# A change to a kernel

A Trainium2 kernel in raw Bass. Each change is traced through the code before it is run; then its result is given, and at the end why.

## The inputs

From the reference program:

~~~python
D_MODEL = 1024
BATCH = 1
SEQ = 1024
DEPTH = 2
GRID_W = 64
CTX_LEN = 256
N_MIXERS = 2
POS_BASE = 10000.0
EPS = 1e-6
CONV_WIDTH = 31
CONV_PAD = CONV_WIDTH // 2
GLA_HEADS = 4
GLA_KEY_DIM = D_MODEL // 2
GLA_VAL_DIM = D_MODEL
GLA_HEAD_K = GLA_KEY_DIM // GLA_HEADS
GLA_HEAD_V = GLA_VAL_DIM // GLA_HEADS
GLA_GATE_RANK = 16
GLA_GATE_NORM = 16.0
GLA_CHUNK = 64
GLA_IN_DIM = 2 * GLA_KEY_DIM + 2 * GLA_VAL_DIM + 2 * GLA_GATE_RANK
MOE_GROUPS = 4
MOE_PER_GROUP = 8
MOE_EXPERTS = MOE_GROUPS * MOE_PER_GROUP
MOE_TOP_K = 2
MOE_FF = D_MODEL // 2
MOE_BLOCK = 128
N_CONV_LAYERS = (DEPTH + 1) // 2
N_GLA_LAYERS = DEPTH // 2
kernel_name = 'hybrid_conv_gla_hmoe_prefix_dit'
_drawn_inputs = setup_inputs
def setup_inputs(seed: int = 0) -> dict:
    key = jax.random.key(seed)
    ks = iter(jax.random.split(key, 32))
    nrm = lambda shape, scale: jax.random.normal(next(ks), shape, jnp.float32) * scale
    d, l, lc, lg = D_MODEL, DEPTH, N_CONV_LAYERS, N_GLA_LAYERS
    e, f = MOE_EXPERTS, MOE_FF
    return {
        'x': nrm((BATCH, SEQ, d), 1.0),
        'c': nrm((BATCH, d), 1.0),
        'ctx': nrm((BATCH, CTX_LEN, d), 1.0),
        'c_ctx': nrm((d,), 1.0),
        'ada_w': nrm((l, d, 6 * d), 0.5 * d ** -0.5),
        'ada_b': nrm((l, 6 * d), 0.01),
        'norm_g': 1.0 + nrm((l, 2, d), 0.01),
        'final_g': 1.0 + nrm((d,), 0.01),
        'conv_pw1_w': nrm((lc, d, 2 * d), d ** -0.5),
        'conv_pw1_b': nrm((lc, 2 * d), 0.01),
        'conv_dw_w': nrm((lc, CONV_WIDTH, d), CONV_WIDTH ** -0.5),
        'conv_dw_b': nrm((lc, d), 0.01),
        'conv_ln_g': 1.0 + nrm((lc, d), 0.01),
        'conv_ln_b': nrm((lc, d), 0.01),
        'conv_pw2_w': nrm((lc, d, d), d ** -0.5),
        'conv_pw2_b': nrm((lc, d), 0.01),
        'gla_w_in': nrm((lg, d, GLA_IN_DIM), d ** -0.5),
        'gla_gk_up': nrm((lg, 2, GLA_GATE_RANK, GLA_KEY_DIM), GLA_GATE_RANK ** -0.5),
        'gla_gk_b': nrm((lg, 2, GLA_KEY_DIM), 0.1),
        'gla_head_g': 1.0 + nrm((lg, GLA_VAL_DIM), 0.01),
        'gla_w_o': nrm((lg, GLA_VAL_DIM, d), GLA_VAL_DIM ** -0.5),
        'moe_wg': nrm((l, d, MOE_GROUPS), d ** -0.5),
        'moe_bg': nrm((l, MOE_GROUPS), 0.01),
        'moe_wr': nrm((l, d, e), d ** -0.5),
        'moe_br': nrm((l, e), 0.01),
        'moe_w1': nrm((l, e, d, f), d ** -0.5),
        'moe_w3': nrm((l, e, d, f), d ** -0.5),
        'moe_w2': nrm((l, e, f, d), f ** -0.5),
    }
def setup_inputs(seed=0):
    import zlib
    import numpy as np
    out = dict(_drawn_inputs(seed))
    spreads = {}
    factors = {'ctx': 4.592,
     'c_ctx': 6.733,
     'ada_b': 3.537,
     'norm_g': 5.117,
     'final_g': 5.743,
     'conv_pw1_b': 8.0,
     'conv_dw_b': 8.0,
     'conv_ln_g': 8.0,
     'conv_ln_b': 8.0,
     'conv_pw2_b': 8.0,
     'gla_gk_b': 5.562,
     'gla_head_g': 8.0,
     'moe_bg': 6.245,
     'moe_br': 7.661}
    for name, (base, spread) in spreads.items():
        noise = np.random.default_rng([zlib.crc32(name.encode()), seed]).standard_normal(out[name].shape)
        drawn = base * np.exp(spread * noise) if base else spread * noise
        out[name] = __import__('jax').numpy.asarray(drawn.astype(out[name].dtype))
    for name, factor in factors.items():
        out[name] = (out[name] * factor).astype(out[name].dtype)
    return out
~~~

## The kernel

This version passes the check below. Parts that the changes do not touch are left out, as marked.

~~~python
import concourse.bass as bass
from concourse import mybir
import numpy as np
from contextlib import ExitStack
F32 = mybir.dt.float32
F32R = mybir.dt.float32r
I32 = mybir.dt.int32
U32 = mybir.dt.uint32
ACT = mybir.ActivationFunctionType
ALU = mybir.AluOpType
AX = mybir.AxisListType
ds = bass.ds
P = 128
D = 1024
KC = D // P
SEQ, CTX_LEN, GRID_W = 1024, 256, 64
TOK = SEQ + CTX_LEN
TILES = TOK // P
CTX_TILES = CTX_LEN // P
N = 512
EPS = 1e-6
TAPS, PAD = 31, 15
HEADS, DK, DV, CHUNK, RANK = 4, 128, 256, 64, 16
GLA_IN = 2 * HEADS * DK + 2 * HEADS * DV + 2 * RANK
GROUPS, PER_GROUP, EXPERTS, FF, BLK = 4, 8, 32, 512, 128
LAT, CTX = 0, 1
SH1, SC1, G1, SH2, SC2, G2 = range(6)
STREAMS = [(CTX, 0, CTX_TILES // 2, 0), (LAT, CTX_TILES, (TILES - CTX_TILES) // 2, CTX_TILES // 2)]
LAT_STREAMS = [(LAT, CTX_TILES, 1, 0), (LAT, CTX_TILES + 2, (TILES - CTX_TILES) // 2 - 1, 1)]
# ... lines 30 to 35 left out
class Phase:
    POOL_DMA = ("stored", "h_stored", "o_stored", "gathered")
    pool_dma = []
    def __init__(self, nc, ctx, name):
        self.pool_used = 0
        self.nc, self.ctx, self.name, self.sems = nc, ctx, name, {}
    def sb(self, name, shape, dt=F32):
        return self.ctx.enter_context(self.nc.sbuf_tensor(f"{self.name}_{name}", shape, dt))
    def ps(self, name, shape, dt=F32):
        return self.ctx.enter_context(self.nc.psum_tensor(f"{self.name}_{name}", shape, dt))
    def sem(self, name):
        if name not in self.sems and name.rstrip("01234567") in self.POOL_DMA:
            if self.pool_used == len(self.pool_dma):
                self.pool_dma.append(self.nc.alloc_semaphore(f"pool_dma{self.pool_used}"))
            self.sems[name] = self.pool_dma[self.pool_used]
            self.pool_used += 1
        if name not in self.sems:
            self.sems[name] = self.ctx.enter_context(self.nc.semaphore(f"{self.name}_{name}"))
        return self.sems[name]
    def close(self):
        numbers = sorted(sem.num for sem in self.sems.values())
        with self.nc.Block() as block:
            @block.gpsimd
            def _(pool):
                for sem in self.pool_dma[:self.pool_used]:
                    pool.dma_reset(range(sem.num, sem.num + 1))
# ... lines 62 to 66 left out
def chain(ph, eng, name):
    done = [0]
    def link(ins):
        done[0] += 1
        ins.then_inc(ph.sem(name), 1)
        eng.wait_ge(ph.sem(name), done[0])
    return link
def product3(pe, out, xh, xl, wh, wl, start, stop):
    pe.matmul(out, xh, wh, start=start, stop=False)
    pe.matmul(out, xh, wl, start=False, stop=False)
    return pe.matmul(out, xl, wh, start=False, stop=stop)
class Split:
# ... lines 79 to 84 stand in the diff
        s = ph.sem
        rows = (SH1, SC1)
        craw = ph.sb("craw", [P, 2, KC])
        w = [ph.sb(f"w{m}", [P, KC, D]) for m in rows]
        row = ph.sb("row", [2, len(rows), D])
# ... lines 90 to 92 left out
        pos_row = [ph.sb(f"pos_row{b}", [P, N]) for b in range(4)]
        pos_col = ph.sb("pos_col", [P, N])
        lat_tiles = TILES - CTX_TILES
        with nc.Block() as block:
            @block.sync
            def _(sp):
                for k, src in enumerate((d.c[0, :], d.c_ctx)):
                    sp.dma_start(craw[:, k, :], src.rearrange("(p k) -> p k", k=KC)).then_inc(s("c_loaded"), 16)
                for m in rows:
                    for h in range(2):
                        cols = slice(h * N, (h + 1) * N)
                        sp.dma_start(w[m][:, :, cols], d.ada_w[0, :, m * D + h * N:m * D + (h + 1) * N]
                                     .rearrange("(p k) n -> p k n", k=KC)).then_inc(s(f"w_loaded{m}{h}"), 16)
# ... lines 106 to 112 left out
                for k, stream in enumerate((LAT, CTX)):
                    sp.dma_start(d.mods[0, stream, 0:len(rows), :], row[k:k + 1, :, :]).then_inc(s("mods_stored"), 16)
# ... lines 115 to 118 left out
            def _(act):
# ... lines 120 to 122 left out
                act.dma_start(d.xs[0:CTX_LEN, :], d.ctx[0, :, :]).then_inc(s("ctx_copied"), 16)
                for h in range(P // GRID_W):
                    act.dma_start(pos_col[h * GRID_W:(h + 1) * GRID_W, :], d.pos_col).then_inc(s("col_loaded"), 16)
                for t in range(lat_tiles):
# ... lines 127 to 129 left out
                    act.dma_start(xin[b][:, :], d.x[0, t * P:(t + 1) * P, :]).then_inc(s(f"x_loaded{b}"), 16)
                    for h in range(P // GRID_W):
                        r = t * (P // GRID_W) + h
                        act.dma_start(pos_row[b][h * GRID_W:(h + 1) * GRID_W, :],
                                      d.pos_row[r, :].partition_broadcast(GRID_W)).then_inc(s(f"x_loaded{b}"), 16)
                act.wait_ge(s("ctx_copied"), 16)
            @block.tensor
            def _(pe):
                pe.wait_ge(s("c_ready"), 1)
                for m in rows:
                    for h in range(2):
                        pe.wait_ge(s(f"w_loaded{m}{h}"), 16)
# ... lines 142 to 146 left out
            def _(dve):
                dve.wait_ge(s("col_loaded"), 32)
                for t in range(lat_tiles):
                    b = t % 4
                    dve.wait_ge(s(f"x_loaded{b}"), 48 * (t // 4 + 1))
                    for half, table in ((0, pos_row[b]), (1, pos_col)):
                        cols = slice(half * N, (half + 1) * N)
# ... lines 154 to 156 left out
                for m in rows:
                    dve.wait_ge(s("acc_ready"), m + 1)
                    dve.tensor_tensor(row[:, m, :], acc[m][0:2, :], bias[:, m, :], ALU.add).then_inc(s("rows_done"), 1)
        ph.close()
def norm_stage(ph, nc, d, layer, which, streams, ht, hd):
# ... lines 162 to 171 left out
    pt = [ph.ps(f"pt{b}", [P, KC, P]) for b in range(2)]
    sh_row, sc_row = (SH1, SC1) if which == 0 else (SH2, SC2)
    total = sum(pairs for _, _, pairs, _ in streams)
    def sync(sp):
        for st, t0, pairs, before in streams:
            with sp.Fori(0, pairs) as i:
                for b in range(2):
                    row = (i * 2 + (t0 + b)) * P
# ... lines 180 to 182 left out
    def pool(pl):
        if hd is None:
            return
        for st, t0, pairs, before in streams:
            with pl.Fori(0, pairs) as i:
                for b in range(2):
                    row = (i * 2 + (t0 + b)) * P
# ... lines 190 to 193 left out
    def scalar(act):
        for st in (LAT, CTX):
# ... lines 196 to 208 left out
        def high(b, n, tile):
            act.wait_ge(s(f"t_ready{b}"), n)
            act.activation(ht.hi[:, :, ds(tile * P, P)], pt[b][:, :, :], ACT.Copy).then_inc(s(f"ht_hi{b}"), 1)
        for st, t0, pairs, before in streams:
# ... lines 213 to 220 left out
    def vector(dve):
        dve.memset(eps[:, :], EPS).then_inc(s("eps_set"), 1)
        dve.wait_ge(s("tables"), 96)
        for st in (LAT, CTX):
# ... lines 225 to 239 left out
        def low(b, n, tile):
            dve.wait_ge(s(f"ht_hi{b}"), n)
            dve.tensor_tensor(ht.lo[:, :, ds(tile * P, P)], pt[b][:, :, :],
                              ht.hi[:, :, ds(tile * P, P)].bitcast(F32), ALU.subtract).then_inc(s(f"ht_lo{b}"), 1)
        for st, t0, pairs, before in streams:
# ... lines 245 to 254 left out
        for st, t0, pairs, before in streams:
# ... lines 256 to 267 left out
        ph = Phase(nc, ctx, f"norm{layer}{which}")
# ... lines 269 to 277 left out
def conv_taps(nc, d, ht, vt, vecs, cs):
    with ExitStack() as ctx:
        ph = Phase(nc, ctx, "taps")
        s = ph.sem
        raw = [ph.sb(f"raw{b}", [P, KC, 2, P]) for b in range(2)]
# ... lines 283 to 297 left out
        pairs = KC // 2
        with nc.Block() as block:
            @block.sync
            def _(sp):
# ... lines 302 to 307 left out
                def load(b, i):
                    for h in range(2):
                        src = d.pw1_w[:, ds((i * 2 + b) * P + h * D, P)].rearrange("(k p) n -> p k n", p=P)
                        sp.dma_start(raw[b][:, :, h, :], src).then_inc(s(f"w_loaded{b}"), 16)
# ... lines 312 to 340 left out
            def _(pool):
                for b in range(2):
                    pool.memset(u[b][:, :], 0.0).then_inc(s("u_zero"), 1)
                def low(b, i):
                    pool.wait_ge(s(f"w_hi{b}"), i + 1)
                    pool.tensor_tensor(w.lo[:, :, :, :], raw[b][:, :, :, :], w.hi[:, :, :, :].bitcast(F32),
                                       ALU.subtract).then_inc(s(f"w_lo{b}"), 1)
# ... lines 348 to 408 left out
            def _(act):
                act.preload_act_table(ACT.Sigmoid)
                def high(b, i, first):
                    act.wait_ge(s(f"w_loaded{b}"), i * 32 + 32)
                    if not (first and b == 0):
                        act.wait_ge(s(f"z_ready2{1 - b}"), i + b)
                    act.activation(w.hi[:, :, :, :], raw[b][:, :, :, :], ACT.Copy).then_inc(s(f"w_hi{b}"), 1)
                def take_units(b, i, first):
                    for j, unit in enumerate(ADA_UNITS):
# ... lines 418 to 423 left out
                        act.activation(ada_sum[:, :], ada_acc[0:2, :], ACT.Copy).then_inc(s("ada_taken"), 1)
# ... lines 425 to 437 left out
                with act.Fori(1, pairs) as i:
# ... lines 439 to 441 left out
                    high(1, i, False)
# ... lines 443 to 446 left out
            def _(dve):
# ... lines 448 to 451 left out
                def chunk(b, i):
                    n = i + 1
                    dve.tensor_copy(vec[b][:, :], vecs[:, ds(i * 2 + b, 1), :].rearrange("p o v -> p (o v)"))\
                        .then_inc(s(f"vec_ready{b}"), 1)
                    dve.wait_ge(s(f"vec_ready{b}"), n)
                    for g, (t0, m, c0) in enumerate(CONV_GROUPS):
# ... lines 458 to 463 stand in the diff
                    dve.tensor_scalar(acc[1][:, :], u[b][:, 1:1 + CONV_OUT], vec[b][:, 1:2], None, ALU.mult)\
                        .then_inc(s(f"tap1{b}"), 1)
                    for k in range(2, TAPS):
                        q = k % 2
                        dve.wait_ge(s(f"tap{q}{b}"), i * len(range(q, TAPS, 2)) + k // 2)
                        dve.scalar_tensor_tensor(acc[q][:, :], u[b][:, k:k + CONV_OUT], vec[b][:, k:k + 1],
                                                 acc[q][:, :], ALU.mult, ALU.add).then_inc(s(f"tap{q}{b}"), 1)
                    for q in range(2):
                        dve.wait_ge(s(f"tap{q}{b}"), n * len(range(q, TAPS, 2)))
                    dve.tensor_tensor(vt[:, ds(i * 2 + b, 1), :].rearrange("p o n -> p (o n)"), acc[0][:, :],
                                      acc[1][:, :], ALU.add).then_inc(s("taps_summed"), 1)
# ... lines 475 to 481 left out
AHEAD = [(CTX, 0, 1, 0, None), (LAT, CTX_TILES, 1, 1, CTX), (LAT, CTX_TILES + 2, TILES // 2 - 2, 2, LAT)]
def conv_out(nc, d, vt, vecs):
# ... lines 484 to 491 stand in the diff
        eps = ph.sb("eps", [P, 1])
        dev = [ph.sb(f"dev{b}", [P, KC, P]) for b in range(2)]
# ... lines 494 to 496 left out
        act_t = [Split(nc, ctx, f"pw2_act{b}", [P, KC, P]) for b in range(2)]
        x = [ph.sb(f"x{b}", [P, D]) for b in range(2)]
        y = [ph.sb(f"y{b}", [P, D]) for b in range(2)]
        mean = [ph.ps(f"mean{b}", [P, N]) for b in range(2)]
        var = [ph.ps(f"var{b}", [P, N]) for b in range(2)]
        py = [ph.ps(f"py{b}", [P, D]) for b in range(2)]
        def vcol(i, b, t0):
            return (i * 2 + (t0 + b)) * P + (0 if t0 < CTX_TILES else GAP - PAD - CTX_LEN)
        with nc.Block() as block:
            @block.sync
            def _(sp):
                sp.dma_start(mean_w[:, :], d.mean_w).then_inc(s("tables"), 16)
# ... lines 509 to 518 stand in the diff
                            if before:
                                sp.wait_ge(s(f"stored{b}"), (i + before) * 16)
                            sp.dma_start(x[b][:, :], d.xs[ds((i * 2 + (t0 + b)) * P, P), :])\
# ... lines 522 to 531 stand in the diff
                            pool.wait_ge(s(f"x_ready{b}"), i + (before + 1))
                            pool.dma_start(d.xs[ds((i * 2 + (t0 + b)) * P, P), :], x[b][:, :])\
                                .then_inc(s(f"stored{b}"), 16)
                for b in range(2):
                    pool.wait_ge(s(f"stored{b}"), 16 * (TILES // 2))
            @block.tensor
            def _(pe):
                def average(what, b, i, t0):
                    for k in range(KC):
                        if what == "mean":
                            out, src = mean[b], vt[:, k, ds(vcol(i, b, t0), P)]
# ... lines 543 to 546 left out
                def product(b, n, before):
                    pe.wait_ge(s(f"act_lo{b}"), n)
                    if before:
                        pe.wait_ge(s(f"biased{b}"), n - 1)
                    for h in range(2):
                        for k in range(KC):
                            cols = slice(h * N, (h + 1) * N)
                            last = product3(pe, py[b][:, cols], act_t[b].hi[:, k, :], act_t[b].lo[:, k, :],
                                            w.hi[:, k, cols], w.lo[:, k, cols], k == 0, k == KC - 1)
                    last.then_inc(s(f"y_ready{b}"), 1)
                pe.wait_ge(s("tables"), 64)
                for st, t0, pairs, before, prev in AHEAD:
                    with pe.Fori(0, pairs) as i:
                        n = i + (before + 1)
                        for b in range(2):
                            if before:
# ... lines 563 to 569 stand in the diff
                            pe.wait_ge(s(f"sq_ready{b}"), n)
                            if before:
                                pe.wait_ge(s(f"root_ready{b}"), n - 1)
                            average("var", b, i, t0)
                        if before:
                            product(1, n - 1, before - 1)
                for b in range(2):
# ... lines 577 to 585 stand in the diff
                        n = i + (before + 1)
                        for b in range(2):
                            act.wait_ge(s(f"dev_ready{b}"), n)
# ... lines 589 to 604 left out
                        for b in range(2):
                            act.wait_ge(s(f"act_ready{b}"), n)
                            if before:
                                act.wait_ge(s(f"y_ready{b}"), n - 1)
                            act.activation(act_t[b].hi[:, :, :], sq[b][:, :, :], ACT.Copy).then_inc(s(f"act_hi{b}"), 1)
            @block.vector
            def _(dve):
                def low(b, n):
                    dve.wait_ge(s(f"act_hi{b}"), n)
                    dve.tensor_tensor(act_t[b].lo[:, :, :], sq[b][:, :, :], act_t[b].hi[:, :, :].bitcast(F32),
                                      ALU.subtract).then_inc(s(f"act_lo{b}"), 1)
                def add(b, n, st):
                    dve.wait_ge(s(f"y_ready{b}"), n)
                    dve.tensor_tensor(y[b][:, :], py[b][:, :], bias[:, :], ALU.add).then_inc(s(f"biased{b}"), 1)
                    dve.wait_ge(s(f"biased{b}"), n)
                    dve.tensor_tensor(y[b][:, :], y[b][:, :], gate[:, st, :], ALU.mult).then_inc(s(f"gated{b}"), 1)
                    dve.wait_ge(s(f"gated{b}"), n)
# ... lines 622 to 627 stand in the diff
                        n = i + (before + 1)
                        for b in range(2):
                            dve.wait_ge(s(f"mean_ready{b}"), n)
                            if before:
                                dve.wait_ge(s(f"act_ready{b}"), n - 1)
                            dve.tensor_tensor(dev[b][:, :, :], vt[:, :, ds(vcol(i, b, t0), P)],
                                              mean[b][:, 0:P].unsqueeze(1).to_broadcast([P, KC, P]), ALU.subtract)\
                                .then_inc(s(f"dev_ready{b}"), 1)
                        if before:
                            add(0, n - 1, prev)
                        for b in range(2):
# ... lines 639 to 641 left out
                            dve.tensor_tensor(dev[b][:, :, :], dev[b][:, :, :],
                                              rstd[:, b:b + 1, :].to_broadcast([P, KC, P]), ALU.mult)\
# ... lines 644 to 651 left out
def route(nc, d, layer, streams, ht, plan):
    t0 = streams[0][1]
# ... lines 654 to 656 left out
    with ExitStack() as ctx:
        ph = Phase(nc, ctx, f"route{layer}")
        s = ph.sem
        raw = ph.sb("raw", [P, KC, width])
# ... lines 661 to 663 left out
        before = ph.sb("before", [P, P])
# ... lines 665 to 695 left out
        pt = ph.ps("pt", [P, nt, width])
# ... lines 697 to 842 left out
class Plan:
    def __init__(self, nc, ctx, layer, tiles):
        self.blocks = 2 * tiles + EXPERTS
        self.fewest = 2 * tiles
        def sb(name, shape, dt):
            return ctx.enter_context(nc.sbuf_tensor(f"plan{layer}_{name}", shape, dt))
        self.slot = sb("slot", [P, 2, tiles], I32)
        self.weight = sb("weight", [P, 2, tiles], F32)
        self.token = sb("token", [P, self.blocks + 1], I32)
        self.block = sb("block", [1, self.blocks + 2], I32)
        self.fresh = sb("fresh", [1, self.blocks], I32)
def experts(nc, d, layer, plan):
    FC = FF // P
    nb = plan.blocks
    with ExitStack() as ctx:
        ph = Phase(nc, ctx, f"moe{layer}")
        s = ph.sem
        shapes = {"w1": [P, KC, FF], "w3": [P, KC, FF], "w2": [P, FC, D]}
        raw = {m: ph.sb(f"{m}_raw", sh) for m, sh in shapes.items()}
        hi = {m: ph.sb(f"{m}_hi", sh, F32R) for m, sh in shapes.items()}
        lo = {m: ph.sb(f"{m}_lo", sh, F32R) for m, sh in shapes.items()}
        half = {m: sh[1] // 2 for m, sh in shapes.items()}
        dram = {"w1": d.w1, "w3": d.w3, "w2": d.w2}
# ... lines 866 to 880 left out
        py = ph.ps("py", [P, D])
        MATS = ("w1", "w3", "w2")
        def blocks(eng, body, tail=None, otherwise=None):
# ... lines 884 to 903 left out
        with nc.Block() as block:
# ... lines 905 to 952 left out
            def _(pe):
# ... lines 954 to 958 left out
                def out_product(n, before, least):
# ... lines 960 to 962 left out
                    for h in range(2):
                        pe.wait_ge(s(f"w2_lo{h}"), n)
                        for c in range(2):
                            for k in range(h * half["w2"], (h + 1) * half["w2"]):
                                cols = slice(c * N, (c + 1) * N)
# ... lines 968 to 996 left out
                def high(m, n, before, least):
                    for h in range(2):
                        cut = slice(h * half[m], (h + 1) * half[m])
                        act.wait_ge(s(f"{m}_raw{h}"), n * 16)
                        if h == 0 and least:
                            act.wait_ge(s(f"{m}_done"), before)
                        act.activation(hi[m][:, cut, :], raw[m][:, cut, :], ACT.Copy).then_inc(s(f"{m}_hi{h}"), 1)
# ... lines 1004 to 1045 left out
                def low(m, n):
                    for h in range(2):
                        cut = slice(h * half[m], (h + 1) * half[m])
                        dve.wait_ge(s(f"{m}_hi{h}"), n)
                        dve.tensor_tensor(lo[m][:, cut, :], raw[m][:, cut, :], hi[m][:, cut, :].bitcast(F32),
                                          ALU.subtract).then_inc(s(f"{m}_lo{h}"), 1)
# ... lines 1052 to 1088 left out
    t0 = streams[0][1]
    with ExitStack() as ctx:
        ph = Phase(nc, ctx, f"comb{layer}")
# ... lines 1092 to 1101 left out
        total = sum(p for _, _, p, _ in streams)
# ... lines 1103 to 1188 left out
LAT_TILES = TILES - CTX_TILES
# ... lines 1190 to 1196 left out
        ph = Phase(nc, ctx, "glav")
        s = ph.sem
        raw = ph.sb("raw", [P, KC, N])
# ... lines 1200 to 1207 left out
                def load(g):
                    c0 = QK + g * N
                    if g:
                        sp.wait_ge(s("w_lo"), g)
                    sp.dma_start(raw[:, :, :], d.w_in[:, c0:c0 + N].rearrange("(k p) n -> p k n", p=P))\
                        .then_inc(s("w_loaded"), 16)
# ... lines 1214 to 1241 left out
                def high(g):
                    act.wait_ge(s("w_loaded"), 16 * (g + 1))
                    if g >= 2:
                        act.wait_ge(s("acc_ready"), starts[g - 1])
                    act.activation(w[g % 2].hi[:, :, :], raw[:, :, :], ACT.Copy).then_inc(s("w_hi"), 1)
# ... lines 1247 to 1262 left out
def gla_keys(nc, d, ht, qk, cum):
    with ExitStack() as ctx:
        ph = Phase(nc, ctx, "glak")
        s = ph.sem
        raw = ph.sb("raw", [P, KC, P])
# ... lines 1268 to 1270 left out
        low = [ph.sb(f"low{r}", [RANK + 1, TOK]) for r in range(2)]
# ... lines 1272 to 1279 left out
        pairs = chunks // 2
        units = [(t, r) for t in range(TILES) for r in range(2)]
        with nc.Block() as block:
# ... lines 1283 to 1290 left out
                def load(b, i):
                    sp.dma_start(raw[:, :, :], d.w_in[:, ds((i * 2 + b) * P, P)].rearrange("(k p) n -> p k n", p=P))\
                        .then_inc(s(f"w_loaded{b}"), 16)
# ... lines 1294 to 1351 left out
            def _(act):
# ... lines 1353 to 1361 left out
                def high(b, i, first):
                    act.wait_ge(s(f"w_loaded{b}"), i * 16 + 16)
                    if not first:
                        act.wait_ge(s(f"qk_summed2{b}"), i)
                    act.activation(w[b].hi[:, :, :], raw[:, :, :], ACT.Copy).then_inc(s(f"w_hi{b}"), 1)
# ... lines 1367 to 1422 left out
def gla_scan(nc, d, qk, cum):
    with ExitStack() as ctx:
        ph = Phase(nc, ctx, "scan")
# ... lines 1426 to 1442 left out
        def after(eng, what, r, b, n, first, per=1):
# ... lines 1444 to 1449 left out
        with nc.Block() as block:
# ... lines 1451 to 1465 left out
            def _(pool):
# ... lines 1467 to 1469 left out
                for st, ta, tb, pairs, before in SCAN:
                    if st == CTX:
                        continue
                    with pool.Fori(0, pairs) as i:
                        for b in range(2):
                            for r in range(2):
                                row = (tile(i, b, r, ta, tb) - CTX_TILES) * P
# ... lines 1477 to 1547 left out
            def _(act):
                act.preload_act_table(ACT.Exp)
                for st, ta, tb, pairs, before in SCAN:
                    with act.Fori(0, pairs) as i:
                        n, first = i + (before + 1), before == 0
                        m, first_lat = i + before, before == 1
                        for b in range(2):
# ... lines 1555 to 1569 left out
                            for r in range(2):
                                act.wait_ge(s(f"turned{r}{b}"), n)
                                after(act, "pds1", r, b, n, first, 2)
                                act.activation(kst[r][:, :, :], pkst[:, :, :], ACT.Copy).then_inc(s(f"kst{r}{b}"), 1)
# ... lines 1574 to 1580 left out
            def _(dve):
# ... lines 1582 to 1585 left out
                for st, ta, tb, pairs, before in SCAN:
                    with dve.Fori(0, pairs) as i:
                        n, first = i + (before + 1), before == 0
                        m, first_lat = i + before, before == 1
                        for b in range(2):
                            for r in range(2):
# ... lines 1592 to 1595 left out
                                dve.tensor_tensor(chunks(t_["cl"][r][:, :, :]),
                                                  cv[:, :, :, LAST[r]:LAST[r] + 1].to_broadcast(shape), cv,
                                                  ALU.subtract).then_inc(s(f"cl{r}{b}"), 1)
                                if st == LAT:
                                    after(dve, "ek", r, b, m, first_lat)
                                    dve.tensor_tensor(chunks(t_["cr"][r][:, :, :]), cv,
                                                      cv[:, :, :, REF[r]:REF[r] + 1].to_broadcast(shape),
                                                      ALU.subtract).then_inc(s(f"cr{r}{b}"), 1)
# ... lines 1604 to 1634 left out
                            for j in range(2):
                                for r in range(2):
                                    c = order(r)[j]
                                    end = c * CHUNK + LAST[r]
                                    for half in range(2):
# ... lines 1640 to 1644 left out
                                        for h in range(half * 2, half * 2 + 2):
                                            last = dve.scalar_tensor_tensor(
                                                state[r][:, h, :], state[r][:, h, :], t_["es"][r][:, h, end:end + 1],
# ... lines 1648 to 1659 stand in the diff
        eps = ph.sb("eps", [P, 1])
        o = [[ph.sb(f"o{r}{b}", [P, HEADS, DV]) for b in range(2)] for r in range(2)]
        gate = [ph.sb(f"gate{b}", [P, HEADS, DV]) for b in range(2)]
# ... lines 1663 to 1665 left out
        ot = [Split(nc, ctx, f"wo_ot{b}", [P, KC, P]) for b in range(2)]
        y = [ph.sb(f"y{b}", [P, D]) for b in range(2)]
        pt = [ph.ps(f"pt{b}", [P, KC, P]) for b in range(2)]
        py = [ph.ps(f"py{b}", [P, D]) for b in range(2)]
        total = LAT_TILES // 2
        with nc.Block() as block:
            @block.sync
            def _(sp):
# ... lines 1674 to 1683 stand in the diff
                        for b in range(2):
                            row = (i * 2 + (t0 + b - CTX_TILES)) * P
                            if before:
                                sp.wait_ge(s(f"turned{b}"), n - 1)
                            for r in range(2):
                                sp.dma_start(o[r][b][:, :, :].rearrange("p h n -> p (h n)"), d.od[r, ds(row, P), :])\
                                    .then_inc(s(f"o_loaded{b}"), 16)
                            sp.dma_start(gate[b][:, :, :].rearrange("p h n -> p (h n)"), d.gd[ds(row, P), :])\
                                .then_inc(s(f"o_loaded{b}"), 16)
                            if before:
                                sp.wait_ge(s(f"stored{b}"), (n - 1) * 16)
# ... lines 1695 to 1700 stand in the diff
                            pool.wait_ge(s(f"x_ready{b}"), i + (before + 1))
                            pool.dma_start(d.xs[ds((i * 2 + (t0 + b)) * P, P), :], x[b][:, :])\
                                .then_inc(s(f"stored{b}"), 16)
                for b in range(2):
# ... lines 1705 to 1715 stand in the diff
                                pe.wait_ge(s(f"ot_lo{b}"), n - 1)
                            for k in range(KC):
# ... lines 1718 to 1741 stand in the diff
                            act.wait_ge(s(f"o_added{b}"), n)
                            for h in range(HEADS):
                                last = act.activation(junk[:, h, :], o[0][b][:, h, :], ACT.Square,
# ... lines 1745 to 1751 left out
                        for b in range(2):
                            act.wait_ge(s(f"turned{b}"), n)
                            if before:
                                act.wait_ge(s(f"y_ready{b}"), n - 1)
# ... lines 1756 to 1768 stand in the diff
                            dve.wait_ge(s(f"o_loaded{b}"), n * 48)
                            dve.tensor_tensor(o[0][b][:, :, :], o[0][b][:, :, :], o[1][b][:, :, :], ALU.add)\
                                .then_inc(s(f"o_added{b}"), 1)
                            dve.tensor_tensor(gate[b][:, :, :].rearrange("p h n -> p (h n)"),
                                              gate[b][:, :, :].rearrange("p h n -> p (h n)"), head_g[:, :], ALU.mult)\
                                .then_inc(s(f"gain{b}"), 1)
                        for b in range(2):
# ... lines 1776 to 1779 left out
                            for h in range(HEADS):
                                last = dve.scalar_tensor_tensor(o[0][b][:, h, :], o[0][b][:, h, :],
# ... lines 1782 to 1799 stand in the diff
def moe(nc, d, layer, streams, final):
    with ExitStack() as ctx:
        plan = Plan(nc, ctx, layer, TILES - streams[0][1])
        with ExitStack() as inner:
            ht = Split(nc, inner, f"ht_moe{layer}", [P, KC, TOK])
# ... lines 1805 to 1808 left out
def conv_layer(nc, d, cs):
    with ExitStack() as ctx:
        vt = ctx.enter_context(nc.sbuf_tensor("taps_out", [P, KC, CONV_OUT], F32))
        vecs = ctx.enter_context(nc.sbuf_tensor("channel_vectors", [P, KC, VEC_ROWS], F32))
        with ExitStack() as inner:
            ht = Split(nc, inner, "ht_conv", [P, KC, TOK])
# ... lines 1815 to 1837 left out
class Dram:
    def __init__(self, nc, a, out):
        def scratch(name, shape, dt=F32):
            return nc.dram_tensor("scratch_" + name, shape, dt, kind="Internal").ap()
        self.x, self.c, self.ctx, self.c_ctx = a["in_x"], a["in_c"], a["in_ctx"], a["in_c_ctx"]
        self.ada_w, self.ada_b, self.norm_g, self.final_g = a["in_ada_w"], a["in_ada_b"], a["in_norm_g"], a["in_final_g"]
        self.pw1_w, self.pw1_b = a["in_conv_pw1_w"][0], a["in_conv_pw1_b"]
        self.dw_w, self.dw_b = a["in_conv_dw_w"][0], a["in_conv_dw_b"]
        self.ln_g, self.ln_b = a["in_conv_ln_g"], a["in_conv_ln_b"]
        self.pw2_w, self.pw2_b = a["in_conv_pw2_w"][0], a["in_conv_pw2_b"]
        self.w_in, self.gk_up, self.gk_b = a["in_gla_w_in"][0], a["in_gla_gk_up"][0], a["in_gla_gk_b"][0]
        self.head_g, self.w_o = a["in_gla_head_g"], a["in_gla_w_o"][0]
        self.wg, self.bg, self.wr, self.br = a["in_moe_wg"], a["in_moe_bg"], a["in_moe_wr"], a["in_moe_br"]
        self.w1, self.w3, self.w2 = a["in_moe_w1"], a["in_moe_w3"], a["in_moe_w2"]
        self.pos_row, self.pos_col, self.ident = a["const_pos_row"], a["const_pos_col"], a["const_ident"]
        self.mean_w, self.ones, self.before = a["const_mean_w"], a["const_ones"], a["const_before"]
        self.iota, self.token = a["const_iota"], a["const_token"]
        self.cums, self.seen = a["const_cums"], a["const_seen"]
        self.out = out if len(out.shape) == 2 else out[0]
        self.xs = scratch("residual", (TOK, D))
        self.mods = scratch("modulation", (2, 2, 6, D))
        self.hd = scratch("experts_in", (TOK, D))
        self.vd = scratch("gla_values", (TOK, D))
        self.gd = scratch("gla_gates", (SEQ, D))
        self.od = scratch("gla_out", (2, SEQ, D))
        self.yd = scratch("experts_out", (MAX_BLOCKS * BLK, D))
# ... lines 1864 to 1902 left out
~~~

## The check

Each version is built for the chip and then run in the instruction-level simulator with its race detector on. The run must end, and the outputs must be finite and agree with the reference within bounds. A version can fail by a data race, a semaphore race, a deadlock, NaN or inf, wrong values, a read of memory that it has not written, or a refusal by the build. The simulator fills memory that was never written with NaN and refuses most reads of bytes that still belong to an earlier tile. The race detector takes semaphore waits and drains, with what follows from them, as order. Queue order serves between TensorE's matmuls and transposes, except in the row-tile case below; on another engine it does not order a compute instruction's write after an earlier compute instruction's read, whatever the distance. It also counts as data races, when nothing orders them, two engines on one PSUM bank and 32-partition quadrant, reads included; two matmuls from different row tiles of one tiling mode into one bank and quadrant; and two Pool instructions in which different Q7 cores both read or both write the same 16 partitions, the cores being counted from each operand's start partition. A wait on an engine's compute instruction covers its earlier compute instructions. Most reads of SBUF or PSUM bytes last written under another tensor's name are refused, padding included.

## Change 1, to the kernel above

~~~diff
--- before.py
+++ after.py
@@ -79,6 +79,33 @@
     def __init__(self, nc, ctx, name, shape, side="left"):
         self.hi = ctx.enter_context(nc.sbuf_tensor(name + "_hi", shape, F32R, side=side))
         self.lo = ctx.enter_context(nc.sbuf_tensor(name + "_lo", shape, F32R, side=side))
+class SquareWeights:
+    SLOTS = 4
+    def __init__(self, ph, nc, ctx, name, dram):
+        self.ph, self.dram = ph, dram
+        self.raw = ph.sb("w_raw", [P, self.SLOTS, D])
+        self.w = Split(nc, ctx, name, [P, KC, D])
+    def load(self, sp):
+        s = self.ph.sem
+        for k in range(KC):
+            if k >= self.SLOTS:
+                sp.wait_ge(s(f"w_lo{k % 2}"), (k - self.SLOTS) // 2 + 1)
+            sp.dma_start(self.raw[:, k % self.SLOTS, :], self.dram[k * P:(k + 1) * P, :])\
+                .then_inc(s(f"w_loaded{k % self.SLOTS}"), 16)
+    def high(self, act):
+        s = self.ph.sem
+        for k in range(KC):
+            act.wait_ge(s(f"w_loaded{k % self.SLOTS}"), 16 * (k // self.SLOTS + 1))
+            act.activation(self.w.hi[:, k, :], self.raw[:, k % self.SLOTS, :], ACT.Copy).then_inc(s("w_hi"), 1)
+    def low(self, eng, odd):
+        s = self.ph.sem
+        for k in range(odd, KC, 2):
+            eng.wait_ge(s("w_hi"), k + 1)
+            eng.tensor_tensor(self.w.lo[:, k, :], self.raw[:, k % self.SLOTS, :], self.w.hi[:, k, :].bitcast(F32),
+                              ALU.subtract).then_inc(s(f"w_lo{odd}"), 1)
+    def wait(self, pe):
+        for odd in range(2):
+            pe.wait_ge(self.ph.sem(f"w_lo{odd}"), KC // 2)
 def modulation(nc, d, cs):
     with ExitStack() as ctx:
         ph = Phase(nc, ctx, "ada")
@@ -458,6 +485,7 @@
                         dve.wait_ge(s(f"sig_ready{g}{b}"), n)
                         dve.scalar_tensor_tensor(u[b][:, c0:c0 + m], za[g][:, 0:m], vec[b][:, V_BA:V_BA + 1],
                                                  sg[g][:, 0:m], ALU.add, ALU.mult).then_inc(s(f"u_ready{g}{b}"), 1)
+                    for g in range(3):
                         dve.wait_ge(s(f"u_ready{g}{b}"), n)
                     dve.tensor_scalar(acc[0][:, :], u[b][:, 0:CONV_OUT], vec[b][:, 0:1], vec[b][:, V_DWB:V_DWB + 1],
                                       ALU.mult, ALU.add).then_inc(s(f"tap0{b}"), 1)
@@ -484,8 +512,8 @@
     with ExitStack() as ctx:
         ph = Phase(nc, ctx, "pw2")
         s = ph.sem
-        raw = ph.sb("raw", [P, 2, D])
-        w = Split(nc, ctx, "pw2_w", [P, KC, D])
+        weights = SquareWeights(ph, nc, ctx, "pw2_w", d.pw2_w)
+        w = weights.w
         mean_w = ph.sb("mean_w", [P, P])
         bias = ph.sb("bias", [P, D])
         gate = ph.sb("gate", [P, 2, D])
@@ -509,10 +537,7 @@
                 sp.dma_start(bias[:, :], d.pw2_b[0, :].partition_broadcast(P)).then_inc(s("tables"), 16)
                 for st in (LAT, CTX):
                     sp.dma_start(gate[:, st, :], d.mods[0, st, G1, :].partition_broadcast(P)).then_inc(s("tables"), 16)
-                for k in range(KC):
-                    if k >= 2:
-                        sp.wait_ge(s("w_lo"), k - 1)
-                    sp.dma_start(raw[:, k % 2, :], d.pw2_w[k * P:(k + 1) * P, :]).then_inc(s(f"w_loaded{k % 2}"), 16)
+                weights.load(sp)
                 for st, t0, pairs, before in STREAMS:
                     with sp.Fori(0, pairs) as i:
                         for b in range(2):
@@ -522,10 +547,7 @@
                                 .then_inc(s(f"x_loaded{b}"), 16)
             @block.gpsimd
             def _(pool):
-                for k in range(KC):
-                    pool.wait_ge(s("w_hi"), k + 1)
-                    pool.tensor_tensor(w.lo[:, k, :], raw[:, k % 2, :], w.hi[:, k, :].bitcast(F32), ALU.subtract)\
-                        .then_inc(s("w_lo"), 1)
+                weights.low(pool, 1)
                 for st, t0, pairs, before in STREAMS:
                     with pool.Fori(0, pairs) as i:
                         for b in range(2):
@@ -563,7 +585,7 @@
                                 pe.wait_ge(s(f"dev_ready{b}"), n - 1)
                             average("mean", b, i, t0)
                         if before == 1:
-                            pe.wait_ge(s("w_lo"), KC)
+                            weights.wait(pe)
                         if before:
                             product(0, n - 1, before - 1)
                         for b in range(2):
@@ -577,9 +599,7 @@
                     product(b, TILES // 2, 1)
             @block.scalar
             def _(act):
-                for k in range(KC):
-                    act.wait_ge(s(f"w_loaded{k % 2}"), 16 * (k // 2 + 1))
-                    act.activation(w.hi[:, k, :], raw[:, k % 2, :], ACT.Copy).then_inc(s("w_hi"), 1)
+                weights.high(act)
                 act.wait_ge(s("eps_set"), 1)
                 for st, t0, pairs, before, prev in AHEAD:
                     with act.Fori(0, pairs) as i:
@@ -622,6 +642,7 @@
                     dve.wait_ge(s(f"x_loaded{b}"), n * 16)
                     dve.tensor_tensor(x[b][:, :], x[b][:, :], y[b][:, :], ALU.add).then_inc(s(f"x_ready{b}"), 1)
                 dve.memset(eps[:, :], EPS).then_inc(s("eps_set"), 1)
+                weights.low(dve, 0)
                 dve.wait_ge(s("tables"), 64)
                 for st, t0, pairs, before, prev in AHEAD:
                     with dve.Fori(0, pairs) as i:
@@ -1648,12 +1669,13 @@
                                                 pds[:, h, :], ALU.mult, ALU.add)
                                         last.then_inc(s(f"state{half}{r}{b}"), 1)
         ph.close()
+PAIRS_AHEAD = [(CTX_TILES, 1, 0), (CTX_TILES + 2, 1, 1), (CTX_TILES + 4, LAT_TILES // 2 - 2, 2)]
 def gla_output(nc, d):
     with ExitStack() as ctx:
         ph = Phase(nc, ctx, "wo")
         s = ph.sem
-        raw = ph.sb("raw", [P, 2, D])
-        w = Split(nc, ctx, "wo_w", [P, KC, D])
+        weights = SquareWeights(ph, nc, ctx, "wo_w", d.w_o)
+        w = weights.w
         ident = ph.sb("ident", [P, P])
         head_g = ph.sb("head_g", [P, D])
         res_gate = ph.sb("res_gate", [P, D])
@@ -1674,10 +1696,7 @@
                 sp.dma_start(ident[:, :], d.ident).then_inc(s("tables"), 16)
                 sp.dma_start(head_g[:, :], d.head_g[0, :].partition_broadcast(P)).then_inc(s("tables"), 16)
                 sp.dma_start(res_gate[:, :], d.mods[1, LAT, G1, :].partition_broadcast(P)).then_inc(s("tables"), 16)
-                for k in range(KC):
-                    if k >= 2:
-                        sp.wait_ge(s("w_lo"), k - 1)
-                    sp.dma_start(raw[:, k % 2, :], d.w_o[k * P:(k + 1) * P, :]).then_inc(s(f"w_loaded{k % 2}"), 16)
+                weights.load(sp)
                 for st, t0, pairs, before in LAT_STREAMS:
                     with sp.Fori(0, pairs) as i:
                         n = i + (before + 1)
@@ -1695,6 +1714,7 @@
                             sp.dma_start(x[b][:, :], d.xs[ds(row + CTX_LEN, P), :]).then_inc(s(f"x_loaded{b}"), 16)
             @block.gpsimd
             def _(pool):
+                weights.low(pool, 1)
                 for st, t0, pairs, before in LAT_STREAMS:
                     with pool.Fori(0, pairs) as i:
                         for b in range(2):
@@ -1705,11 +1725,24 @@
                     pool.wait_ge(s(f"stored{b}"), 16 * total)
             @block.tensor
             def _(pe):
+                def product(b, n, before):
+                    pe.wait_ge(s(f"ot_lo{b}"), n)
+                    if before:
+                        pe.wait_ge(s(f"y_gated{b}"), n - 1)
+                    for h in range(2):
+                        cols = slice(h * N, (h + 1) * N)
+                        for k in range(KC):
+                            last = product3(pe, py[b][:, cols], ot[b].hi[:, k, :], ot[b].lo[:, k, :],
+                                            w.hi[:, k, cols], w.lo[:, k, cols], k == 0, k == KC - 1)
+                    last.then_inc(s(f"y_ready{b}"), 1)
                 pe.wait_ge(s("tables"), 48)
-                pe.wait_ge(s("w_lo"), KC)
-                for st, t0, pairs, before in LAT_STREAMS:
+                for t0, pairs, before in PAIRS_AHEAD:
                     with pe.Fori(0, pairs) as i:
                         n = i + (before + 1)
+                        if before == 1:
+                            weights.wait(pe)
+                        if before:
+                            product(0, n - 1, before - 1)
                         for b in range(2):
                             pe.wait_ge(s(f"gated{b}"), n)
                             if before:
@@ -1718,24 +1751,16 @@
                                 h, c = divmod(k * P, DV)
                                 last = pe.transpose(pt[b][:, k, :], o[0][b][:, h, c:c + P], ident[:, :])
                             last.then_inc(s(f"turned{b}"), 1)
-                        for b in range(2):
-                            pe.wait_ge(s(f"ot_lo{b}"), n)
-                            if before:
-                                pe.wait_ge(s(f"y_gated{b}"), n - 1)
-                            for h in range(2):
-                                cols = slice(h * N, (h + 1) * N)
-                                for k in range(KC):
-                                    last = product3(pe, py[b][:, cols], ot[b].hi[:, k, :], ot[b].lo[:, k, :],
-                                                    w.hi[:, k, cols], w.lo[:, k, cols], k == 0, k == KC - 1)
-                            last.then_inc(s(f"y_ready{b}"), 1)
+                        if before:
+                            product(1, n - 1, before - 1)
+                for b in range(2):
+                    product(b, total, 1)
             @block.scalar
             def _(act):
                 act.preload_act_table(ACT.Sqrt)
-                for k in range(KC):
-                    act.wait_ge(s(f"w_loaded{k % 2}"), 16 * (k // 2 + 1))
-                    act.activation(w.hi[:, k, :], raw[:, k % 2, :], ACT.Copy).then_inc(s("w_hi"), 1)
+                weights.high(act)
                 act.wait_ge(s("eps_set"), 1)
-                for st, t0, pairs, before in LAT_STREAMS:
+                for t0, pairs, before in PAIRS_AHEAD:
                     with act.Fori(0, pairs) as i:
                         n = i + (before + 1)
                         for b in range(2):
@@ -1756,13 +1781,20 @@
                             act.activation(ot[b].hi[:, :, :], pt[b][:, :, :], ACT.Copy).then_inc(s(f"ot_hi{b}"), 1)
             @block.vector
             def _(dve):
+                def low(b, n):
+                    dve.wait_ge(s(f"ot_hi{b}"), n)
+                    dve.tensor_tensor(ot[b].lo[:, :, :], pt[b][:, :, :], ot[b].hi[:, :, :].bitcast(F32),
+                                      ALU.subtract).then_inc(s(f"ot_lo{b}"), 1)
+                def add(b, n):
+                    dve.wait_ge(s(f"y_ready{b}"), n)
+                    dve.tensor_tensor(y[b][:, :], py[b][:, :], res_gate[:, :], ALU.mult).then_inc(s(f"y_gated{b}"), 1)
+                    dve.wait_ge(s(f"y_gated{b}"), n)
+                    dve.wait_ge(s(f"x_loaded{b}"), n * 16)
+                    dve.tensor_tensor(x[b][:, :], x[b][:, :], y[b][:, :], ALU.add).then_inc(s(f"x_ready{b}"), 1)
                 dve.memset(eps[:, :], EPS).then_inc(s("eps_set"), 1)
-                for k in range(KC):
-                    dve.wait_ge(s("w_hi"), k + 1)
-                    dve.tensor_tensor(w.lo[:, k, :], raw[:, k % 2, :], w.hi[:, k, :].bitcast(F32), ALU.subtract)\
-                        .then_inc(s("w_lo"), 1)
+                weights.low(dve, 0)
                 dve.wait_ge(s("tables"), 48)
-                for st, t0, pairs, before in LAT_STREAMS:
+                for t0, pairs, before in PAIRS_AHEAD:
                     with dve.Fori(0, pairs) as i:
                         n = i + (before + 1)
                         for b in range(2):
@@ -1782,18 +1814,14 @@
                                                                 stat[:, b, 2, h:h + 1], gate[b][:, h, :],
                                                                 ALU.mult, ALU.mult)
                             last.then_inc(s(f"gated{b}"), 1)
-                        for b in range(2):
-                            dve.wait_ge(s(f"ot_hi{b}"), n)
-                            dve.tensor_tensor(ot[b].lo[:, :, :], pt[b][:, :, :], ot[b].hi[:, :, :].bitcast(F32),
-                                              ALU.subtract).then_inc(s(f"ot_lo{b}"), 1)
-                        for b in range(2):
-                            dve.wait_ge(s(f"y_ready{b}"), n)
-                            dve.tensor_tensor(y[b][:, :], py[b][:, :], res_gate[:, :], ALU.mult)\
-                                .then_inc(s(f"y_gated{b}"), 1)
-                            dve.wait_ge(s(f"y_gated{b}"), n)
-                            dve.wait_ge(s(f"x_loaded{b}"), n * 16)
-                            dve.tensor_tensor(x[b][:, :], x[b][:, :], y[b][:, :], ALU.add)\
-                                .then_inc(s(f"x_ready{b}"), 1)
+                        if before:
+                            add(0, n - 1)
+                        low(0, n)
+                        if before:
+                            add(1, n - 1)
+                        low(1, n)
+                for b in range(2):
+                    add(b, total)
         ph.close()
 MAX_BLOCKS = 2 * TILES + EXPERTS
 OUT_SHAPE = (1, SEQ, D)
~~~

### Trace

1. The hunks in order.
 - New class `SquareWeights`: four raw slots `w_raw`, Split `w`, semaphores `w_loaded0..3`, `w_hi`, `w_lo0`, `w_lo1`.
 - `conv_taps`: the `u_ready{g}{b}` waits move out of the group loop into `for g in range(3)`.
 - `conv_out` allocation: `raw` of 2 rows becomes `w_raw` of 4.
 - `conv_out` sync, gpsimd, tensor, scalar and vector: the weight loops become `load`, `low(pool, 1)`, `wait`, `high`, `low(dve, 0)`.
 - `PAIRS_AHEAD` added; `gla_output` allocation as in `conv_out`.
 - `gla_output` sync: `weights.load(sp)`; its pair loop stays on `LAT_STREAMS`. gpsimd gains `low(pool, 1)`.
 - `gla_output` tensor: `product` of pair n-1 runs during pair n, with a tail. Scalar: `high` and new loop bounds.
 - `gla_output` vector: `low`, `add` as helpers; `add` of pair n-1 is delayed into pair n, with a tail.

2. The ring in `SquareWeights`, KC = 8, SLOTS = 4. Loads k = 0..3 go to slots 0..3 without a wait. k = 4 waits `w_lo0` >= (4-4)//2+1 = 1, which is k = 0's subtraction; k = 5 waits `w_lo1` >= 1 (k = 1); k = 6 waits `w_lo0` >= 2 (k = 2); k = 7 waits `w_lo1` >= 2 (k = 3). Each names the last reader of the slot being overwritten. The ScalarE reader of that slot is covered too, because `low` waits `w_hi` >= k+1 first. `w_loaded{k % 4}` is waited at 16 and then 32, one DMA in flight per semaphore, so partial increments of two DMAs cannot mix. `wait` asks 4 of each `w_lo`, and `range(odd, 8, 2)` yields 4 increments. The ring closes.

3. Operands of `low`. Pool reads `raw` and `w.hi`, writes `w.lo`, all SBUF, starting at partition 0; VectorE the same. Pool touches no PSUM. Every Q7 core works on its own 16 partitions with the same start in each operand, so no two cores share partitions. VectorE's two SBUF inputs start in one quadrant, so the Vector hang rule does not apply. The even and odd `k` rows of `w.lo` are disjoint. Names are `pw2_w_raw` beside `pw2_w_hi`/`pw2_w_lo`, and `wo_w_raw` likewise: no clash. Growth is 8 KiB per partition in each phase. The printed `conv_out` tensors with 16 KiB of raw, 64 KiB of weights and 16 KiB of `act_t` leave room by a wide margin, though some declarations are left out.

4. `conv_taps`. Is u complete before tap 0? The three `scalar_tensor_tensor` writes go to `u[b][:, c0:c0 + m]`, separate columns by group, and the first tap follows waits on `u_ready0`, `u_ready1` and `u_ready2` at n. The definition of `CONV_GROUPS` is left out; 1280 tokens at at most 512 columns, with the context apart, fit three groups, as `range(3)` assumes. The writes to u after the earlier trip's reads stay ordered by the waits for all taps at the end of `chunk`. Closed on the printed lines.

5. `conv_out`, can the new VectorE prologue block? VectorE does `eps`, then waits `w_hi` 1, 3, 5, 7; ScalarE's `high` waits only `w_loaded`; SP waits only `w_lo`; Pool waits only `w_hi`. Sync loads the tables before the weights. The chain k = 0 load, high, low, k = 4 load has no cycle. PE reads `w` only after `weights.wait(pe)` at `before == 1`, the place of the former wait. Closed.

6. `gla_output`, trip counts. `PAIRS_AHEAD` gives 1 + 1 + 2 = 4 pairs with n = 1, 2, 3, 4, and `LAT_STREAMS` gives 1 + 3 = 4. `product(b, total, 1)` and `add(b, total)` with total = 4 finish the last pair. Counts agree.

7. `gla_output`, PE against VectorE at n = 2. PE runs `weights.wait`, then `product(0, 1, 0)` on `ot_lo0` >= 1, which VectorE posts in trip 1 via `low(0, 1)`. It then waits `gated` at 2 for the transposes, then `product(1, 1, 0)`. `py[0]` is freed by `y_gated0`, posted in `add`. Those two engines alone make no cycle: VectorE's `add(0, 1)` wants `y_ready0` >= 1, which PE issues before any wait on trip 2's `gated`.

8. SP against VectorE is the remaining pair. SP's order for a pair, per b, is: wait `turned{b}` >= n-1, three loads incrementing `o_loaded{b}` by 48, then `sp.wait_ge(s(f"stored{b}"), (n - 1) * 16)`, then the x load. All of it lies in one `for b in range(2)` loop. Does the delayed `add` keep step with that wait?
 Trip n = 1, `before` = 0: both b are loaded without waits; `o_loaded0` = `o_loaded1` = 48. VectorE trip 1 adds, gates, and does `low(0, 1)`, `low(1, 1)`; no `add`, so `x_ready0` stays 0.
 Trip n = 2 on SP, b = 0: `turned0` >= 1 holds after PE's first transposes; three loads bring `o_loaded0` to 96; then SP waits `stored0` >= 16.
 `stored0` is raised only by Pool's store after `pool.wait_ge(s(f"x_ready{b}"), i + (before + 1))`, that is `x_ready0` >= 1. `x_ready0` is raised only in `add(0, ...)`, whose first call is `add(0, 1)` in VectorE's trip 2.

9. VectorE trip 2, in program order: the loop over b opens with `dve.wait_ge(s(f"o_loaded{b}"), n * 48)`. For b = 0, 96 is met. For b = 1, `o_loaded1` must reach 96, but it stands at 48: SP issues b = 1's trip 2 loads only after the `stored0` wait. `add(0, n - 1)` comes after this loop and after the `gated` loop, so VectorE cannot reach it.
 The cycle: SP waits `stored0` = 16; Pool waits `x_ready0` = 1; VectorE waits `o_loaded1` = 96; those loads sit behind SP's wait. Before the change, `add` ran inside the same trip, so `x_ready0` = 1 came before trip 2. `conv_out` avoids it because its SP loop loads only x there and its VectorE trip waits on no SP load before `add(0, n - 1, prev)`.

10. Can anything break the cycle? The printed `o_loaded` increments are the three SP DMAs per tile, and ScalarE and PE do not increment `x_ready` or `stored`. Buffers do not matter, and timing does not: every wait is on a fixed value. No earlier fault was found, with steps 2 to 5 closing the changed code that runs first.

11. Weighing: the ring, the conv change and the PE reorder hold. The delayed `add` against SP's unchanged `stored{b}` wait between the loads of b = 0 and b = 1 stops `gla_output` in its second pair on every schedule. The forecast is a deadlock.

Verdict before the run: it deadlocks (chance of passing: 3 in 100).

### Result

The version deadlocked.

~~~text
DeadlockException: Deadlock detected!
simulate(): machine quiescent with 16 timeline(s) still parked — deadlock:
  Core 0: DVE waits for SP, SP waits for PL, PL waits for DVE.
  The program has branches, so an instruction said to be still to come may never run.
  Core 0: DVE is stuck at I-10118 (TensorTensor, kernel.py:1802): wo_o_loaded1 (Sem144) is 48 and must be >= 96. SP I-9498 (DMACopy, kernel.py:1708) would add 16, but comes 3 instructions after I-12700, where SP is stuck; 2 more instructions would add to it.
  Core 0: SP is stuck at I-12700 (FusedRegOps, just before kernel.py:1714): pool_dma0 (Sem157) is 0 and must be >= 16. PL I-9531 (DMACopy, kernel.py:17
~~~

## Trying a fix

Steps 8 and 9 found this fault: `wo_o_loaded1` at 48 below 96 is VectorE's wait, and `pool_dma0` at 0 below 16 is SP's wait on `stored0`. A repair must issue both tiles' `o` and `gate` loads before either `stored{b}` wait.

~~~diff
--- before.py
+++ after.py
@@ -1710,4 +1710,6 @@
                             sp.dma_start(gate[b][:, :, :].rearrange("p h n -> p (h n)"), d.gd[ds(row, P), :])\
                                 .then_inc(s(f"o_loaded{b}"), 16)
+                        for b in range(2):
+                            row = (i * 2 + (t0 + b - CTX_TILES)) * P
                             if before:
                                 sp.wait_ge(s(f"stored{b}"), (n - 1) * 16)
~~~

In trip 2 both `o_loaded{b}` reach 96 after `turned{b}` >= 1, so VectorE reaches `add(0, 1)`, whose `x_loaded0` was raised in trip 1. Pool can then store and release SP. The tail's `x_loaded{b}` of 64 needs only `stored{b}` of 48, from trip 4. Counts, space and buffer guards stay the same. The remaining risk is a race that the deadlock hid, or one in a left-out line; the printed reuse of `y`, `ot` and `py` stays ordered. Chance of passing: 90 in 100.

The patched version passed the check.

The run confirms that the load order was what stopped the version, and the check found no second fault behind it; the patched version was not run on a chip. The patch cures the fault and keeps the whole change. It changes one more order: b = 0's `x` load now follows b = 1's three loads and its `turned1` wait. The try says a repair "must issue both tiles'" loads first. That is too strong: calling VectorE's `add(0, n - 1)` before the `o_loaded` loop would also break the cycle.

## Why change 1 failed

The rule comes from the code: each engine's wait sits before the increment that the next engine in the cycle is waiting for. In the passing kernel the same wait was harmless, because `add` ran within its own pair and pair 1's store needed nothing from pair 2. A chip should hang too, since the Trainium skill's page "Debugging Trainium Hangs" names unsatisfiable semaphore waits as a cause of hangs; this version was not run on one.

The trace in hindsight. The forecast was right, and steps 8 and 9 decided it. Step 4 rested on the left-out `CONV_GROUPS`, and step 3's space remark on partly left-out declarations. Step 10's claim about ScalarE and PE also covers some left-out lines. The deadlock shows that the run reaches pair 2 of `gla_output`, so the weight prologues of both phases, of which step 5 traced only that of `conv_out`, did not block. The patched version passes with the `SquareWeights` ring, the moved `u_ready` waits and the delayed `add` all kept.

To carry over. When a step is moved later in its engine's order, check every queue that waits on its result, directly or through other engines: whether that wait stands ahead of anything the engine must wait for before it reaches the moved step.
